# A change to a kernel

A Trainium2 kernel in Tile for eight cores. Each change is traced through the code before it is run; then its result is given, and at the end why.

## The inputs

From the reference program:

~~~python
D_MODEL = 2048
BATCH = 1
SEQ = 256
DEPTH = 1
MIX_WIDTH = D_MODEL
ATTN_WIDTH = MIX_WIDTH // 2
N_ATTN_HEADS = 8
HEAD_DIM = ATTN_WIDTH // N_ATTN_HEADS
ROT_DIM = HEAD_DIM // 4
ROPE_THETA = 500000.0
MOBA_BLOCK = 256
MOBA_TOPK = 3
Q_CHUNK = 32
REC_WIDTH = MIX_WIDTH - ATTN_WIDTH
N_REC_BLOCKS = 16
REC_BLOCK_DIM = REC_WIDTH // N_REC_BLOCKS
CONV_WIDTH = 4
RGLRU_C = 8.0
IN_COLS = 3 * ATTN_WIDTH + 2 * REC_WIDTH
D_FF = ((8 * D_MODEL // 3 + 127) // 128) * 128
FFN_HALF = 0.5
EPS = 1e-6
kernel_name = "macaron_moba_rglru_hybrid_layer"
_drawn_inputs = setup_float32
def setup_float32(seed: int = 0) -> dict:
    key = jax.random.key(0)
    ks = jax.random.split(key, 32)
    f32 = jnp.float32
    L = DEPTH
    def nrm(k, shape, scale):
        return jax.random.normal(k, shape, f32) * scale
    def gain(k, n):
        return 1.0 + 0.05 * jax.random.normal(k, (L, n), f32)
    a0 = jax.random.uniform(ks[13], (L, REC_WIDTH), f32, 0.9, 0.999)
    return {
        "x": nrm(ks[0], (BATCH, SEQ, D_MODEL), 1.0),
        "ffn1_pre_g": gain(ks[1], D_MODEL),
        "ffn1_w_gate_up": nrm(ks[2], (L, D_MODEL, 2 * D_FF), D_MODEL ** -0.5),
        "ffn1_w_down": nrm(ks[3], (L, D_FF, D_MODEL), D_FF ** -0.5),
        "ffn1_post_g": gain(ks[4], D_MODEL),
        "mix_pre_g": gain(ks[5], D_MODEL),
        "w_in": nrm(ks[6], (L, D_MODEL, IN_COLS), D_MODEL ** -0.5),
        "conv_w": nrm(ks[7], (L, CONV_WIDTH, REC_WIDTH), CONV_WIDTH ** -0.5),
        "conv_b": nrm(ks[8], (L, REC_WIDTH), 0.01),
        "rg_w_a": nrm(ks[9], (L, N_REC_BLOCKS, REC_BLOCK_DIM, REC_BLOCK_DIM), REC_BLOCK_DIM ** -0.5),
        "rg_b_a": nrm(ks[10], (L, REC_WIDTH), 0.01),
        "rg_w_x": nrm(ks[11], (L, N_REC_BLOCKS, REC_BLOCK_DIM, REC_BLOCK_DIM), REC_BLOCK_DIM ** -0.5),
        "rg_b_x": nrm(ks[12], (L, REC_WIDTH), 0.01),
        "rg_lambda": jnp.log(a0) - jnp.log1p(-a0),
        "attn_out_g": gain(ks[14], ATTN_WIDTH),
        "rec_out_g": gain(ks[15], REC_WIDTH),
        "w_out": nrm(ks[16], (L, MIX_WIDTH, D_MODEL), MIX_WIDTH ** -0.5),
        "mix_post_g": gain(ks[17], D_MODEL),
        "ffn2_pre_g": gain(ks[18], D_MODEL),
        "ffn2_w_gate_up": nrm(ks[19], (L, D_MODEL, 2 * D_FF), D_MODEL ** -0.5),
        "ffn2_w_down": nrm(ks[20], (L, D_FF, D_MODEL), D_FF ** -0.5),
        "ffn2_post_g": gain(ks[21], D_MODEL),
    }
def setup_float32(seed=0):
    import zlib
    import numpy as np
    out = dict(_drawn_inputs(seed))
    spreads = {}
    factors = {'conv_b': 3.109, 'rg_b_a': 42.243, 'rg_b_x': 26.089, 'ffn2_post_g': 3.493}
    for name, (base, spread) in spreads.items():
        noise = np.random.default_rng([zlib.crc32(name.encode()), seed]).standard_normal(out[name].shape)
        drawn = base * np.exp(spread * noise) if base else spread * noise
        out[name] = __import__('jax').numpy.asarray(drawn.astype(out[name].dtype))
    for name, factor in factors.items():
        out[name] = (out[name] * factor).astype(out[name].dtype)
    return out
def setup_inputs():
    return {k: jnp.asarray(v).astype(jnp.bfloat16) for k, v in setup_float32(0).items()}
~~~

## The kernel

This version passes the check below. Lines that stand in the diff are not repeated here, as marked.

~~~python
import numpy as np
import ml_dtypes
from contextlib import ExitStack
import concourse.bass as bass
from concourse import mybir
C8 = ("core_a", "core_b", "hbm")
BF = mybir.dt.bfloat16
F32 = mybir.dt.float32
I32 = mybir.dt.int32
# ... lines 10 to 15 stand in the diff
    return {
        "ffn1_w_down": (None, C8, None),
        "ffn2_w_down": (None, C8, None),
        "w_out": (None, None, C8),
        "conv_w": (None, None, C8),
        "conv_b": (None, C8),
        "rg_w_a": (None, C8, None, None),
        "rg_b_a": (None, C8),
        "rg_w_x": (None, C8, None, None),
        "rg_b_x": (None, C8),
        "rg_lambda": (None, C8),
        "attn_out_g": (None, C8),
# ... lines 28 to 34 stand in the diff
    for m in range(16):
# ... lines 36 to 63 stand in the diff
        sp = es.enter_context(tc.sbuf_pool(name="scr", bufs=2))
        pp = es.enter_context(tc.psum_pool(name="ps", bufs=1))
        ep = tc.alloc_tile_pool(name="early", bufs=1)
        def bank(dt=F32):
            return pp.tile([128, 512 if dt == F32 else 1024], dt, tag="b", bufs=6, name="bk")
# ... lines 69 to 85 stand in the diff
        warm = ep.tile([128, 512], BF, name="warm")
# ... lines 87 to 92 stand in the diff
        Y.dma_start(xt[0][:, 0:1024], x0[0:128, 0:1024])
        Y.dma_start(vg[:], vec("ffn1_pre_g"))
        Y.dma_start(xt[0][:, 1024:2048], x0[0:128, 1024:2048])
        GU = {1: [], 2: []}
        def load_gu(n, k):
            W = ins[f"ffn{n}_w_gate_up"][0].rearrange("(k p) (t c) -> p k t c", p=128, t=2)
# ... lines 99 to 161 stand in the diff
        hAB = [ap.tile([128, 8, 16, 16], BF, name=f"hAB{h}") for h in range(2)]
        mg = two([128, 8, 258], BF, "mg")
        yr = two([128, 256], BF, "yr")
        fin = [hAB[h][:].rearrange("p r k a -> p r (k a)") for h in range(2)]
        shared = [t[:] for hh in recv for t in hh]
        shared += [t[:] for l in (mg, yr, hAB) for t in l]
        cc = es.enter_context(tc.collective(replica_groups=GROUPS, shared_outs=shared, sems=20))
        nsem = [0]
        def xfer(out, in_, **kw):
            s = cc.sems[nsem[0]]
            nsem[0] += 1
            inc = cc.remote_dma_broadcast_einops(out, in_, remote_sem=s, **kw)
            cc.wait_inc(s, inc, acquire=[out])
        A2A = "R (S a) f -> S (R a) f"
        def newton(v, shape, pool, tag, iters=2):
            y = pool.tile(shape, F32, tag=tag + "y", name="rsy")
            t = pool.tile(shape, F32, tag=tag + "t", name="rst")
            V.tensor_scalar(y.bitcast(I32)[:], v.bitcast(I32)[:], -0.5, 1597463007.0, ALU.mult, ALU.add)
            for _ in range(iters):
                V.tensor_tensor(t[:], y[:], y[:], ALU.mult)
                V.scalar_tensor_tensor(t[:], t[:], -0.5, v[:], ALU.mult, ALU.mult)
                V.scalar_tensor_tensor(y[:], t[:], 1.5, y[:], ALU.add, ALU.mult)
# ... lines 184 to 190 stand in the diff
        wps = bank()
        for _ in range(7):
            T.matmul(wps[:], warm[:, 0:128], warm[:], start=True, stop=True)
        hT = [ep.tile([128, 16, 128], BF, name=f"hT1_{h}") for h in range(2)]
        g1 = cp.tile([128, 16], F32, name="g1")
        def x_in(h, q):
            tp = sbank(BF)
            for k in range(4):
                kk = 4 * q + k
                T.transpose(tp[:, 128 * k:128 * k + 128], xt[h][:, 128 * kk:128 * kk + 128], ident[:])
            V.tensor_tensor(
                hT[h][:, 4 * q:4 * q + 4, :], tp[:, 0:512].rearrange("p (k t) -> p k t", k=4),
                g1[:, 4 * q:4 * q + 4].unsqueeze(2).broadcast_to([128, 4, 128]), ALU.mult)
        vps = sbank(BF)
        T.transpose(vps[:, 0:16], vg[:], ident[0:16, 0:16])
        V.tensor_copy(g1[:], vps[:, 0:16])
        for q in range(4):
            x_in(0, q)
        def gu_mm(w, hsrc, k, banks):
            st, en = k == 0, k == 15
            b0, b1, b2 = banks
            plan = []
            for t in range(2):
# ... lines 214 to 234 stand in the diff
                    if cols == 256:
                        V.tensor_tensor(gs.rearrange("p (j t) -> p j t", j=2), g.rearrange("p (j t) -> p j t", j=2),
                                        rbc[0:parts].unsqueeze(1).broadcast_to([parts, 2, 128]), ALU.mult)
# ... lines 238 to 283 stand in the diff
            S.activation(sq2[:], xnew[:].rearrange("p k a -> p (k a)"), ACT.Square)
# ... lines 285 to 291 stand in the diff
            yield
        def ffn1_norm(h):
            ps = sbank()
            for k in range(16):
# ... lines 296 to 389 stand in the diff
        n1 = ffn1_norm(1)
        ep.release()
        mp = tc.alloc_tile_pool(name="mix", bufs=2, reuse_waits="tile")
        xrb = mp.tile([128, 260], BF, bufs=1, name="xrb")
        V.memset(xrb[:, 0:3], 0.0)
        hrec = mp.tile([128, 256], F32, bufs=1, name="hrec")
        qk, vt = [], []
        v3 = lambda o: o.rearrange("p (r a) -> p r a", r=8)
        def proj(h, s, out):
            for k in range(16):
                T.matmul(v3(out), win[s][:, k, :], hAB[h][:, :, k, :], start=k == 0, stop=k == 15)
        def mixer(h):
            t0 = 128 * h
            msg = ap.tile([128, 258], BF, name=f"msg{h}")
            bx = bank()
            proj(h, 3, bx[:, 0:128])
            S.copy(xrb[:, 3 + t0:3 + t0 + 128], bx[:, 0:128])
            yield
            bqk = bank()
            proj(h, 0, bqk[:, 0:128])
            bc = bank()
            for j in range(4):
                T.matmul(bc[:, 0:128], cdg[:, j, :], xrb[:, t0 + j:t0 + j + 128], start=j == 0, stop=j == 3)
            xcb = mp.tile([128, 128], BF, tag="xcb", name="xcb")
            S.activation(xcb[:], bc[:, 0:128], ACT.Identity, bias=cbias)
            xc = mp.tile([128, 128], F32, tag="xc", name="xc")
            V.tensor_scalar(xc[:], bc[:, 0:128], cbias, None, ALU.add)
            proj(h, 1, bqk[:, 128:256])
# ... lines 418 to 423 stand in the diff
            tr = mp.tile([128, 2, 128], F32, tag="tr", name="tr")
            for i in range(2):
                S.activation(tr[:, i, :], bgt[:, 128 * i:128 * i + 128], ACT.Tanh, scale=0.5, bias=bh[:, i:i + 1])
            tv = mp.tile([128, 128], F32, tag="tv", name="tv")
            av = mp.tile([128, 128], F32, tag="av", name="av")
# ... lines 429 to 454 stand in the diff
                T.matmul(bs[:, 0:128], qkb[:, 0, :], qk[0][:, 1, :], start=True, stop=True)
            T.matmul(bs[:, t0:t0 + 128], ident[:], mask, start=True, stop=False)
            T.matmul(bs[:, t0:t0 + 128], qkb[:, 0, :], qkb[:, 1, :], start=False, stop=True)
            sc = 128.0 ** -0.5
            mx = mp.tile([128, 4], F32, tag="mx", name="mx")
            V.tensor_reduce(mx[:, 0:1], bs[:, 0:nk], AX.X, ALU.max)
# ... lines 461 to 489 stand in the diff
            sqr = mp.tile([128, 128], BF, tag="sqr", name="sqr")
            S.activation(sqr[:], rc[:], ACT.Square)
            V.tensor_scalar(msg[:, 128:256], rc[:], grc, None, ALU.mult)
            bo = bank()
            for b in range(h + 1):
                T.matmul(bo[:, 0:128], vt[b][:], pT[:, 128 * b:128 * b + 128], start=b == 0, stop=b == h)
# ... lines 496 to 501 stand in the diff
            V.tensor_copy(msg[:, 256:258], st[:, 0:2])
            xfer(mg[h][:], msg[:], repeat="R p f -> S p R f")
            yield
        def out_proj(h):
            bo = bank()
            for i in range(2):
                for r in range(8):
                    T.matmul(bo[:, 256 * i:256 * i + 256], mg[h][:, r, 128 * i:128 * i + 128], wout[:, 8 * i + r, :],
# ... lines 510 to 517 stand in the diff
            V.scalar_tensor_tensor(yb[:], bo[:, 256:512], ry[:, 1:2], ya[:], ALU.mult, ALU.add)
# ... lines 519 to 535 stand in the diff
        next(n0)
        next(n0)
        next(n0)
        out_proj(1)
        n1 = mix_norm(1)
        hid2 = []
        for h in range(2):
            bks = [bank() for _ in range(3)]
            for k in range(16):
                for f in gu_mm(GU[2][k], hAB[h][:, :, k, :], k, bks):
# ... lines 546 to 601 stand in the diff
~~~

## The check

Each version is built for the chip and then run in the instruction-level simulator with its race detector on. The run must end, and the outputs must be finite and agree with the reference within bounds. A version can fail by a data race, a semaphore race, a deadlock, NaN or inf, wrong values, a read of memory that it has not written, or a refusal by the build. The simulator fills memory that was never written with NaN and refuses most reads of bytes that still belong to an earlier tile. Tile gives a tile its slot at its first write; tiles of one tag take their slots in the order in which the code first writes them, while other ready work may be reordered; a deadlock over slots is found when the kernel is built.

## Change 1, to the kernel above

~~~diff
--- before.py
+++ after.py
@@ -10,6 +10,7 @@
 ACT = mybir.ActivationFunctionType
 ALU = mybir.AluOpType
 AX = mybir.AxisListType
+ENG = mybir.EngineType
 EPS = 1e-6
 GROUPS = [list(range(8))]
 def input_shard_spec():
@@ -28,7 +29,7 @@
         "rec_out_g": (None, C8),
     }
 def _consts():
-    cb = np.zeros((128, 512), np.float32)
+    cb = np.zeros((128, 576), np.float32)
     cb[:, 0:128] = 1.0 / 2048
     q = np.arange(128)
     cb[:, 128:256] = np.where(q[None, :] > q[:, None], -1e30, 0.0)
@@ -36,28 +37,29 @@
         cb[m + 16, 256 + m] = -1.0
         cb[m, 256 + 16 + m] = 1.0
     for p in range(128):
-        cb[p, 288 + p % 16] = 0.5
-    cb[:, 336] = 1.0 / 1024
-    cf = np.zeros((128, 768), np.float32)
+        cb[p, 288 + p % 16] = 1.0
+        cb[p, 304 + 8 * (p % 16) + 7] = 1.0
+    for c in range(8):
+        cb[c, 440 + c:568:8] = 1.0
+    cb[:, 570] = 1.0 / 1024
+    cs = np.zeros((32, 512), np.float32)
     inv = 500000.0 ** (-np.arange(0, 32, 2, dtype=np.float32) / np.float32(32))
     ang = np.arange(256, dtype=np.float32)[None, :] * inv.astype(np.float32)[:, None]
-    cf[0:32, 0:256] = np.concatenate([np.cos(ang), np.cos(ang)], 0)
-    cf[0:32, 256:512] = np.concatenate([np.sin(ang), np.sin(ang)], 0)
-    t = np.arange(128) % 16
-    cf[:, 512:640] = (t[:, None] == t[None, :]) / 2048.0
-    cf[:, 640:768] = 1.0
-    cb[:, 304:320] = cb[:, 288:304]
-    cb[:, 288:304] = 0.0
-    return cb.astype(ml_dtypes.bfloat16), cf
+    cs[:, 0:256] = np.concatenate([np.cos(ang), np.cos(ang)], 0)
+    cs[:, 256:512] = np.concatenate([np.sin(ang), np.sin(ang)], 0)
+    t = np.arange(128) // 8
+    ct = ((t[:, None] == t[None, :]) / 2048.0).astype(np.float32)
+    return cb.astype(ml_dtypes.bfloat16), cs, ct
 def kernel(tc, ins, outs):
     nc = tc.nc
     V, S, T, G, Y = nc.vector, nc.scalar, nc.tensor, nc.gpsimd, nc.sync
     pid = nc.sync.partition_id()
-    cb_np, cf_np = _consts()
+    cb_np, cs_np, ct_np = _consts()
     cb_d = nc.inline_tensor(cb_np, name="cbf16")
-    cf_d = nc.inline_tensor(cf_np, name="cf32")
+    cs_d = nc.inline_tensor(cs_np, name="cossin")
+    ct_d = nc.inline_tensor(ct_np, name="ctok")
     with ExitStack() as es:
-        es.enter_context(tc.manual_schedule(engines={mybir.EngineType.PE}))
+        es.enter_context(tc.manual_schedule(engines={ENG.PE, ENG.Activation, ENG.DVE, ENG.Pool}))
         wp = es.enter_context(tc.sbuf_pool(name="wts", bufs=1))
         cp = es.enter_context(tc.sbuf_pool(name="cst", bufs=1))
         ap = es.enter_context(tc.sbuf_pool(name="act", bufs=1))
@@ -69,17 +71,20 @@
         def sbank(dt=F32):
             return pp.tile([128, 512 if dt == F32 else 1024], dt, tag="s", bufs=2, name="sbk")
         dmas = []
-        def wload(out, in_):
+        def wload(out, in_, depth=3):
             d = Y.dma_start(out, in_)
-            if len(dmas) >= 3:
+            if len(dmas) >= depth:
                 tc.add_manual_dep(
-                    d.ins, dmas[-3].ins.name,
+                    d.ins, dmas[-depth].ins.name,
                     mybir.DependencyInfo(mybir.DependencyClass.Sync, mybir.DependencyReason.DATA),
                     reason="few loads in flight",
                 )
             dmas.append(d)
             return d
+        def lnexp_tables():
+            S.add_instruction(mybir.InstLoadActFuncSet(name=nc.get_next_instruction_name(), ins=[], outs=[], act_func_set_id=6))
         vec = lambda n: ins[n].rearrange("o (k p) -> (o k) p", p=128)
+        lnexp_tables()
         ident = cp.tile([128, 128], BF, name="ident")
         G.memset(ident[:], 0.0)
         G.affine_select(ident[:], ident[:], pattern=[[-1, 128]], compare_op=ALU.not_equal, fill=1.0, base=0, channel_multiplier=1)
@@ -87,6 +92,11 @@
         V.memset(warm[:], 0.0)
         epst = cp.tile([128, 1], F32, name="epst")
         V.memset(epst[:], EPS)
+        dumt = cp.tile([128, 1], F32, name="dumt")
+        onef = cp.tile([128, 128], F32, name="onef")
+        V.memset(onef[:], 1.0)
+        def touch(f):
+            S.activation(dumt[:], epst[:], f)
         xt = [ep.tile([128, 2048], BF, tag="xt", bufs=2, name="xt") for h in range(2)]
         x0 = ins["x"][0]
         vg = cp.tile([16, 128], BF, name="vg1")
@@ -99,63 +109,59 @@
             w = wp.tile([128, 2, 688], BF, tag="wgu", bufs=16, name="wgu")
             wload(w[:], W[:, k, :, bass.ds(pid * 688, 688)])
             GU[n].append(w)
-        KW = [128, 128, 128, 128, 112, 128]
-        wd = [wp.tile([128, 6, 512], BF, name=f"wd{c}") for c in range(4)]
-        for c in range(4):
-            G.memset(wd[c][64:128, 5, :], 0.0)
+        wd = [wp.tile([128, 5, 512], BF, name=f"wd{c}") for c in range(4)]
+        wdt = wp.tile([48, 2048], BF, name="wdt")
         def load_d(n):
             W = ins[f"ffn{n}_w_down"][0]
+            wload(wdt[:], W[640:688, :])
             for c in range(4):
-                cs = slice(512 * c, 512 * c + 512)
-                wload(wd[c][:, 0:4, :], W[0:512, cs].rearrange("(j p) f -> p j f", p=128))
-                wload(wd[c][0:112, 4, :], W[512:624, cs])
-                wload(wd[c][0:64, 5, :], W[624:688, cs])
+                wload(wd[c][:], W[0:640, 512 * c:512 * c + 512].rearrange("(j p) f -> p j f", p=128))
         load_gu(1, 0)
         load_gu(1, 1)
         wload(xt[1][:], x0[128:256, :])
         for k in range(2, 16):
             load_gu(1, k)
         load_d(1)
-        xo = cp.tile([32, 2048], BF, name="xo")
-        for h in range(2):
-            wload(xo[16 * h:16 * h + 16, :], x0[bass.ds(pid * 16 + 128 * h, 16), :])
         win = [wp.tile([128, 16, 128], BF, name=f"win{s}") for s in range(5)]
         WI = ins["w_in"][0].rearrange("(k p) (s c) -> p k s c", p=128, s=5)
-        for s in (3, 0, 1, 4, 2):
+        xo = cp.tile([32, 2048], BF, name="xo")
+        for i, s in enumerate((3, 0, 1, 4, 2)):
             for b in range(2):
                 wload(win[s][:, 8 * b:8 * b + 8], WI[:, 8 * b:8 * b + 8, s, bass.ds(pid * 128, 128)])
+            if i == 0:
+                for h in range(2):
+                    wload(xo[16 * h:16 * h + 16, :], x0[bass.ds(pid * 16 + 128 * h, 16), :], 4)
         wout = wp.tile([128, 16, 256], BF, name="wout")
         WO = ins["w_out"][0].rearrange("(k p) c -> p k c", p=128)
         for b in range(4):
             wload(wout[:, 4 * b:4 * b + 4], WO[:, 4 * b:4 * b + 4])
-        cf = cp.tile([128, 768], F32, name="cf")
-        cb = cp.tile([128, 512], BF, name="cb")
+        cb = cp.tile([128, 576], BF, name="cb")
+        cs = cp.tile([32, 512], F32, name="cs")
+        ct = cp.tile([128, 128], F32, name="ct")
         par = cp.tile([128, 128], BF, name="par")
         G.memset(par[:], 0.0)
         wab = cp.tile([128, 2, 128], BF, name="wab")
         G.memset(wab[:], 0.0)
-        G.dma_start(cf[:], cf_d[:, :])
-        G.dma_start(cb[:], cb_d[:, :])
         for i, n in enumerate(["ffn1_post_g", "mix_pre_g", "mix_post_g", "ffn2_pre_g"]):
             G.dma_start(par[16 * i:16 * i + 16, :], vec(n))
         G.dma_start(par[80:84, :], ins["conv_w"][0])
         for i, n in enumerate(["conv_b", "rg_b_a", "rg_b_x", "rg_lambda", "attn_out_g", "rec_out_g"]):
             G.dma_start(par[84 + i:85 + i, :], ins[n][:, :])
+        G.dma_start(cb[:], cb_d[:, :])
         for i, n in enumerate(["rg_w_a", "rg_w_x"]):
             for b in range(2):
                 G.dma_start(wab[64 * b:64 * b + 64, i, 64 * b:64 * b + 64], ins[n][0, b])
-        gfin = cp.tile([128, 256], BF, name="gfin")
-        for c in range(8):
-            G.dma_start(gfin[16 * c:16 * c + 16, :],
-                        ins["ffn2_post_g"][:, 256 * c:256 * c + 256].broadcast_to([16, 256]))
+        G.dma_start(cs[:], cs_d[:, :])
+        G.dma_start(ct[:], ct_d[:, :])
+        gf8 = cp.tile([8, 256], BF, name="gf8")
+        G.dma_start(gf8[:], ins["ffn2_post_g"].rearrange("o (c f) -> (o c) f", c=8))
         ones = cb[:, 0:128]
         mask = cb[:, 128:256]
         rotm = cb[0:32, 256:288]
-        sel = cb[:, 304:320]
-        selL = cb[:, 304:336]
-        selR = cb[:, 288:320]
-        onec = cb[:, 336:337]
-        onef = cf[:, 640:768]
+        sel = cb[:, 288:304]
+        spread = lambda c: cb[:, 311 - c - 7:439 - c - 7]
+        rep8 = cb[0:8, 440:568]
+        onec = cb[:, 570:571]
         def two(shape, dt, name):
             return [ap.tile(shape, dt, name=f"{name}{h}") for h in range(2)]
         recv = [[ap.tile([128, 1024], BF, name=f"rv{h}{c}") for c in range(2)] for h in range(2)]
@@ -184,7 +190,6 @@
             return y
         def act_rsqrt(src, shape, tag, scale=1.0):
             l = sp.tile(shape, F32, tag=tag, name="lnt")
-            S.add_instruction(mybir.InstLoadActFuncSet(name=nc.get_next_instruction_name(), ins=[], outs=[], act_func_set_id=6))
             S.activation(l[:], src, ACT.Ln, scale=scale, bias=epst[:])
             S.activation(l[:], l[:], ACT.Exp, scale=-0.5)
             return l
@@ -214,21 +219,18 @@
                 for j in range(4):
                     o = 256 * t + 128 * (j % 2)
                     plan.append(((b0, b1)[j // 2][:, o:o + 128], w[:, t, 128 * j:128 * j + 128], t == 0 and j % 2 == 0))
-            plan.append((b2[0:112, 0:128], w[:, 0, 512:624], True))
-            plan.append((b2[0:112, 128:256], w[:, 1, 512:624], False))
+            plan.append((b2[:, 0:128], w[:, 0, 512:640], True))
+            plan.append((b2[:, 128:256], w[:, 1, 512:640], False))
             return [(lambda o=o, lw=lw, f=f: T.matmul(o, lw, hsrc, start=st and f, stop=en, skip_group_check=True))
                     for o, lw, f in plan]
         def gu_tail(ws, hsrc, bk):
-            return [(lambda k=k, t=t: T.matmul(bk[64 * t:64 * t + 64, 256:384], ws[k][:, t, 624:688], hsrc(k), start=False,
+            return [(lambda k=k, t=t: T.matmul(bk[64 * t:64 * t + 48, 256:384], ws[k][:, t, 640:688], hsrc(k), start=False,
                                                stop=k == 15, skip_group_check=True, tile_position=(0, 64 * t)))
                     for k in range(16) for t in range(2)]
-        def ffn_evict(n, h, banks, rbc):
+        def ffn_evict(h, banks, rbc):
             b0, b1, b2 = banks
             hid = ap.tile([128, 6, 128], BF, tag=f"hid{h}", name="hid")
-            V.memset(hid[64:128, 5, :], 0.0)
             def glu(g, u, out, parts, cols, mid=None):
-                th = sp.tile([128, 256], F32, tag="th", bufs=3, name="th")
-                th = th[0:parts, 0:cols]
                 if rbc is not None:
                     gs = sp.tile([128, 256], F32, tag="gs", bufs=3, name="gs")
                     gs = gs[0:parts, 0:cols]
@@ -238,46 +240,61 @@
                     else:
                         V.tensor_tensor(gs, g, rbc[0:parts], ALU.mult)
                     g = gs
-                S.activation(th, g, ACT.Tanh, scale=0.5)
-                m = th if mid is None else mid
-                V.scalar_tensor_tensor(m, th, 1.0, g, ALU.add, ALU.mult)
-                V.tensor_tensor(out, m, u, ALU.mult)
-            for bi, bk in ((0, b0), (1, b1)):
-                glu(bk[:, 0:256], bk[:, 256:512], hid[:, 2 * bi:2 * bi + 2, :].rearrange("p j t -> p (j t)"), 128, 256)
-            glu(b2[0:112, 0:128], b2[0:112, 128:256], hid[0:112, 4, :], 112, 128)
+                if mid is None:
+                    th = sp.tile([128, 256], F32, tag="th", bufs=3, name="th")
+                    mid = th[0:parts, 0:cols]
+                S.activation(mid, g, ACT.Silu)
+                yield
+                V.tensor_tensor(out, mid, u, ALU.mult)
+                yield
             th2 = sp.tile([128, 128], F32, tag="th2", bufs=1, name="th2")
-            glu(b2[0:64, 256:384], b2[64:128, 256:384], hid[0:64, 5, :], 64, 128, th2[64:128, :])
+            gl = [glu(bk[:, 0:256], bk[:, 256:512], hid[:, 2 * bi:2 * bi + 2, :].rearrange("p j t -> p (j t)"), 128, 256)
+                  for bi, bk in ((0, b0), (1, b1))]
+            gl.append(glu(b2[:, 0:128], b2[:, 128:256], hid[:, 4, :], 128, 128))
+            gl.append(glu(b2[0:48, 256:384], b2[64:112, 256:384], hid[0:48, 5, :], 48, 128, th2[64:112, :]))
+            next(gl[0])
+            for i in range(4):
+                if i < 3:
+                    next(gl[i + 1])
+                next(gl[i])
             return hid
         parts = {}
-        def down(n, h, hid, c, scale, insert=None):
+        def down(h, hid, c, scale, insert=None, act=True):
             if c % 2 == 0:
                 parts[h] = sp.tile([128, 1024], BF, tag="part", bufs=3, name="part")
             bk = bank()
             for j in range(6):
-                kw = KW[j]
-                T.matmul(bk[:], hid[0:kw, j, :], wd[c][0:kw, j, :], start=j == 0, stop=j == 5)
+                if j < 5:
+                    T.matmul(bk[:], hid[:, j, :], wd[c][:, j, :], start=j == 0, stop=False)
+                else:
+                    T.matmul(bk[:], hid[0:48, 5, :], wdt[:, 512 * c:512 * c + 512], start=False, stop=True)
                 if insert and j == 2:
                     insert()
             o = parts[h][:, 512 * (c % 2):512 * (c % 2) + 512]
-            if c % 2 == 0:
+            if not (act and c % 2 == 1):
                 V.tensor_scalar(o, bk[:], scale if scale is not None else 1.0, None, ALU.mult)
             else:
                 S.activation(o, bk[:], ACT.Copy, scale=scale if scale is not None else 1.0)
+            if c % 2 == 1:
                 xfer(recv[h][c // 2][:], parts[h][:], rearrange=A2A)
         bck = lambda t: t[:].unsqueeze(1).broadcast_to([128, 16, 16])
         bca = lambda col: col.unsqueeze(2).broadcast_to([128, 16, 16])
-        def stats(sq):
+        def stats(sq, pool_pow):
             ps = sbank()
             for k in range(16):
                 T.matmul(ps[:, 0:16], ones, sq[:, 16 * k:16 * k + 16], start=k == 0, stop=k == 15)
-            return act_rsqrt(ps[:, 0:16], [128, 16], "lnn")
-        def norm_chain(fps, fview, gview, oview, gpre, xres, xnew, hout):
+            if not pool_pow:
+                return act_rsqrt(ps[:, 0:16], [128, 16], "lnn")
+            l = sp.tile([128, 16], F32, tag="lnn", name="lnt")
+            V.tensor_scalar(l[:], ps[:, 0:16], EPS, None, ALU.add)
+            return newton(l, [128, 16], sp, "nn")
+        def norm_chain(fps, fview, gview, oview, gpre, xres, xnew, hout, pool_pow):
             sq = sp.tile([128, 256], BF, tag="sq", name="sq")
             S.activation(sq[:], fps, ACT.Square)
             fg = sp.tile([128, 16, 16], F32, tag="fg", name="fg")
             V.tensor_tensor(oview(fg), fview, gview, ALU.mult)
             yield
-            r = stats(sq)
+            r = stats(sq, pool_pow)
             V.tensor_tensor(fg[:], fg[:], bck(r), ALU.mult)
             V.tensor_tensor(xnew[:], fg[:], xres[:], ALU.add)
             sq2 = sp.tile([128, 256], BF, tag="sq", name="sq")
@@ -285,7 +302,7 @@
             hg = sp.tile([128, 16, 16], F32, tag="hg", bufs=1, name="hg")
             V.tensor_tensor(hg[:], xnew[:], bca(gpre), ALU.mult)
             yield
-            r2 = stats(sq2)
+            r2 = stats(sq2, pool_pow)
             hm = sp.tile([128, 16, 16], BF, tag="hm", name="hm")
             V.tensor_tensor(hm[:], hg[:], bck(r2), ALU.mult)
             xfer(hout[:], hm[:], repeat="R p k a -> S p R k a")
@@ -296,94 +313,114 @@
                 T.matmul(ps[:, 16 * k:16 * k + 16], recv[h][k // 8][:, 128 * (k % 8):128 * (k % 8) + 128], sel,
                          start=True, stop=True)
             yield from norm_chain(ps[:, 0:256], ps[:, 0:256].rearrange("p (k a) -> p k a", k=16), bca(gpost1[:]),
-                                  lambda t: t[:], gmixpre, xres_[h], x1[h], hAB[h])
+                                  lambda t: t[:], gmixpre, xres_[h], x1[h], hAB[h], h == 1)
         def mix_norm(h):
             jr = lambda v: v.rearrange("p (r j) a -> p j r a", j=2)
             ps = sbank()
             for j in range(2):
                 T.matmul(ps[:, 128 * j:128 * j + 128], yr[h][:, 128 * j:128 * j + 128], ident[:], start=True, stop=True)
             yield from norm_chain(ps[:, 0:256], ps[:, 0:256].rearrange("p (j r a) -> p j r a", j=2, r=8), jr(bca(gmixpost)),
-                                  lambda t: jr(t[:]), g2pre, x1[h], x2[h], hAB[h])
+                                  lambda t: jr(t[:]), g2pre, x1[h], x2[h], hAB[h], False)
+        rtok, rbc = [], []
+        def x_stats(h):
+            ssq = sp.tile([128, 2], F32, tag="ssq", name="ssq")
+            junk = sp.tile([128, 1024], BF, tag="part", bufs=3, name="junk")
+            for i in range(2):
+                S.activation(junk[:], xt[h][:, 1024 * i:1024 * i + 1024], ACT.Square, accum_out=ssq[:, i:i + 1])
+            l = sp.tile([128, 1], F32, tag="ssl", name="ssl")
+            S.activation(l[:], ssq[:, 0:1], ACT.Identity, bias=ssq[:, 1:2])
+            r = cp.tile([128, 1], F32, name=f"rtok{h}")
+            S.activation(r[:], l[:], ACT.Ln, scale=1.0 / 2048, bias=epst[:])
+            S.activation(r[:], r[:], ACT.Exp, scale=-0.5)
+            dg = sp.tile([128, 128], F32, tag="dg", name="dg")
+            S.activation(dg[:], ident[:], ACT.Copy, scale=r[:])
+            rtok.append(r)
+            yield
+            ps = sbank()
+            T.matmul(ps[:, 0:128], onef[:], dg[:], start=True, stop=True)
+            rb = cp.tile([128, 128], F32, name=f"rbc{h}")
+            V.tensor_copy(rb[:], ps[:, 0:128])
+            rbc.append(rb)
+            yield
+        prm = cp.tile([128, 128], F32, name="prm")
+        gpost1 = cp.tile([128, 16], F32, name="gpost1")
+        spm = cp.tile([128, 4], F32, name="spm")
+        m4 = cp.tile([128, 1], F32, name="m4")
+        bh = cp.tile([128, 2], F32, name="bh")
+        cdg = cp.tile([128, 4, 128], BF, name="cdg")
+        gfin = cp.tile([128, 256], F32, name="gfin")
+        xres_ = [cp.tile([128, 16, 16], F32, name=f"xres{h}") for h in range(2)]
+        gmixpre, gmixpost, g2pre = prm[:, 16:32], prm[:, 32:48], prm[:, 48:64]
+        cbias, gat, grc = prm[:, 84:85], prm[:, 88:89], prm[:, 89:90]
+        def params():
+            pps = sbank(BF)
+            T.transpose(pps[:, 0:128], par[:], ident[:])
+            V.tensor_copy(prm[:], pps[:, 0:128])
+            lam = prm[:, 87:88]
+            V.tensor_scalar(spm[:, 0:1], lam, -1.0, None, ALU.mult)
+            V.tensor_tensor(spm[:, 1:2], spm[:, 0:1], lam, ALU.min)
+            S.activation(spm[:, 1:2], spm[:, 1:2], ACT.Exp)
+            S.activation(spm[:, 2:3], spm[:, 1:2], ACT.Ln, bias=1.0)
+            touch(ACT.Silu)
+            V.tensor_scalar(spm[:, 0:1], spm[:, 0:1], 0.0, None, ALU.max)
+            V.tensor_scalar(gpost1[:], prm[:, 0:16], 0.5, None, ALU.mult)
+            V.tensor_scalar(bh[:], prm[:, 85:87], 0.5, None, ALU.mult)
+            for j in range(4):
+                V.tensor_scalar(cdg[:, j, :], ident[:], prm[:, 80 + j:81 + j], None, ALU.mult)
+            V.tensor_tensor(spm[:, 0:1], spm[:, 0:1], spm[:, 2:3], ALU.add)
+            V.tensor_scalar(m4[:], spm[:, 0:1], -4.0, None, ALU.mult)
         gub = [[bank() for _ in range(3)] for _ in range(2)]
         lag = []
+        def fill(n):
+            for f in lag[:n]:
+                f()
+            del lag[:n]
+        xs0 = x_stats(0)
+        next(xs0)
         for k in range(16):
             for f in gu_mm(GU[1][k], hT[0][:, k, :], k, gub[0]):
                 f()
             if 2 <= k < 6:
                 x_in(1, k - 2)
+            if k == 6:
+                xs1 = x_stats(1)
+                next(xs1)
+                next(xs0)
+            if k == 10:
+                next(xs1)
+            if k == 13:
+                params()
             lag += gu_mm(GU[1][k], hT[1][:, k, :], k, gub[1])
             if k >= 4:
-                for f in lag[:7]:
-                    f()
-                del lag[:7]
+                fill(7)
         lag += gu_tail(GU[1], lambda k: hT[1][:, k, :], gub[1][2])
         for f in gu_tail(GU[1], lambda k: hT[0][:, k, :], gub[0][2]):
             f()
-        rtok, rbc = [], []
-        for h in range(2):
-            ssq = sp.tile([128, 2], F32, tag="ssq", name="ssq")
-            junk = sp.tile([128, 1024], BF, tag="part", bufs=3, name="junk")
-            for i in range(2):
-                S.activation(junk[:], xt[h][:, 1024 * i:1024 * i + 1024], ACT.Square, accum_out=ssq[:, i:i + 1])
-            V.tensor_tensor(ssq[:, 0:1], ssq[:, 0:1], ssq[:, 1:2], ALU.add)
-            r = cp.tile([128, 1], F32, name=f"rtok{h}")
-            S.activation(r[:], ssq[:, 0:1], ACT.Ln, scale=1.0 / 2048, bias=epst[:])
-            S.activation(r[:], r[:], ACT.Exp, scale=-0.5)
-            dg = sp.tile([128, 128], F32, tag="dg", name="dg")
-            V.tensor_scalar(dg[:], ident[:], r[:], None, ALU.mult)
-            ps = sbank()
-            T.matmul(ps[:, 0:128], onef, dg[:], start=True, stop=True)
-            rb = cp.tile([128, 128], F32, name=f"rbc{h}")
-            V.tensor_copy(rb[:], ps[:, 0:128])
-            rtok.append(r)
-            rbc.append(rb)
-        pps = sbank(BF)
-        T.transpose(pps[:, 0:128], par[:], ident[:])
-        prm = cp.tile([128, 128], F32, name="prm")
-        V.tensor_copy(prm[:], pps[:, 0:128])
-        gpost1 = cp.tile([128, 16], F32, name="gpost1")
-        V.tensor_scalar(gpost1[:], prm[:, 0:16], 0.5, None, ALU.mult)
-        gmixpre, gmixpost, g2pre = prm[:, 16:32], prm[:, 32:48], prm[:, 48:64]
-        lam = prm[:, 87:88]
-        spm = cp.tile([128, 4], F32, name="spm")
-        V.tensor_scalar(spm[:, 0:1], lam, -1.0, None, ALU.mult)
-        V.tensor_tensor(spm[:, 1:2], spm[:, 0:1], lam, ALU.min)
-        V.tensor_scalar(spm[:, 0:1], spm[:, 0:1], 0.0, None, ALU.max)
-        S.activation(spm[:, 1:2], spm[:, 1:2], ACT.Exp)
-        S.activation(spm[:, 2:3], spm[:, 1:2], ACT.Ln, bias=1.0)
-        V.tensor_tensor(spm[:, 0:1], spm[:, 0:1], spm[:, 2:3], ALU.add)
-        m4 = cp.tile([128, 1], F32, name="m4")
-        V.tensor_scalar(m4[:], spm[:, 0:1], -4.0, None, ALU.mult)
-        bh = cp.tile([128, 2], F32, name="bh")
-        V.tensor_scalar(bh[:], prm[:, 85:87], 0.5, None, ALU.mult)
-        cbias, gat, grc = prm[:, 84:85], prm[:, 88:89], prm[:, 89:90]
-        cdg = cp.tile([128, 4, 128], BF, name="cdg")
-        for j in range(4):
-            V.tensor_scalar(cdg[:, j, :], ident[:], prm[:, 80 + j:81 + j], None, ALU.mult)
-        hid = [ffn_evict(1, 0, gub[0], rbc[0][:])]
-        for f in lag[:34]:
-            f()
-        del lag[:34]
-        for c in range(4):
-            down(1, 0, hid[0], c, rtok[0][:])
-            n = 8 if c < 3 else len(lag)
-            for f in lag[:n]:
-                f()
-            del lag[:n]
-        hid.append(ffn_evict(1, 1, gub[1], rbc[1][:]))
-        xps = sbank(BF)
-        for k in range(16):
-            T.transpose(xps[:, 32 * k:32 * k + 32], xo[:, 128 * k:128 * k + 128], ident[0:32, 0:32])
-        xres_ = [cp.tile([128, 16, 16], F32, name=f"xres{h}") for h in range(2)]
-        for h in range(2):
-            V.tensor_copy(xres_[h][:], xps[:, 0:512].rearrange("p (k a) -> p k a", k=16)[:, :, 16 * h:16 * h + 16])
+        hid = [ffn_evict(0, gub[0], rbc[0][:])]
+        fill(36)
+        down(0, hid[0], 0, rtok[0][:])
+        fill(24)
+        down(0, hid[0], 1, rtok[0][:])
+        fill(len(lag))
+        hid.append(ffn_evict(1, gub[1], rbc[1][:]))
+        lnexp_tables()
+        down(0, hid[0], 2, rtok[0][:])
+        down(0, hid[0], 3, rtok[0][:])
         x1 = [cp.tile([128, 16, 16], F32, name=f"x1_{h}") for h in range(2)]
         x2 = [cp.tile([128, 16, 16], F32, name=f"x2_{h}") for h in range(2)]
+        def own_x():
+            xps = sbank(BF)
+            for k in range(16):
+                T.transpose(xps[:, 32 * k:32 * k + 32], xo[:, 128 * k:128 * k + 128], ident[0:32, 0:32])
+            for h in range(2):
+                V.tensor_copy(xres_[h][:], xps[:, 0:512].rearrange("p (k a) -> p k a", k=16)[:, :, 16 * h:16 * h + 16])
         n0 = ffn1_norm(0)
-        down(1, 1, hid[1], 0, rtok[1][:])
-        down(1, 1, hid[1], 1, rtok[1][:], lambda: next(n0))
-        down(1, 1, hid[1], 2, rtok[1][:], lambda: next(n0))
-        down(1, 1, hid[1], 3, rtok[1][:], lambda: next(n0))
+        own_x_n0 = lambda: (own_x(), next(n0))
+        down(1, hid[1], 0, rtok[1][:])
+        down(1, hid[1], 1, rtok[1][:], own_x_n0)
+        down(1, hid[1], 2, rtok[1][:], lambda: next(n0))
+        down(1, hid[1], 3, rtok[1][:], lambda: next(n0))
+        touch(ACT.Exp)
         for k in range(16):
             load_gu(2, k)
         load_d(2)
@@ -418,6 +455,10 @@
             qkb = mp.tile([128, 2, 128], BF, bufs=1, name=f"qk{h}")
             S.copy(qkb[:].rearrange("p s t -> p (s t)"), bqk[:, 0:256])
             qk.append(qkb)
+            cos = cs[:, t0:t0 + 128].unsqueeze(1).broadcast_to([32, 2, 128])
+            sin = cs[:, 256 + t0:256 + t0 + 128].unsqueeze(1).broadcast_to([32, 2, 128])
+            ro = mp.tile([32, 2, 2, 128], F32, tag="ro", bufs=1, name="ro")
+            V.tensor_tensor(ro[:, 0], bqk[0:32, 0:256].rearrange("p (s t) -> p s t", s=2), cos, ALU.mult)
             bgt = bank()
             for i in range(2):
                 T.matmul(bgt[:, 128 * i:128 * i + 128], wab[:, i, :], xcb[:], start=True, stop=True)
@@ -429,26 +470,23 @@
             S.activation(tv[:], tr[:, 0, :], ACT.Tanh, scale=m4[:], bias=m4[:])
             S.activation(av[:], tr[:, 0, :], ACT.Exp, scale=m4[:], bias=m4[:])
             yield
-            cos = cf[0:32, t0:t0 + 128].unsqueeze(1).broadcast_to([32, 2, 128])
-            sin = cf[0:32, 256 + t0:256 + t0 + 128].unsqueeze(1).broadcast_to([32, 2, 128])
             bg = bank()
+            T.matmul(bg[0:32, 256:512], rotm, qkb[0:32].rearrange("p s t -> p (s t)"), start=True, stop=True)
+            V.tensor_tensor(ro[:, 1], bg[0:32, 256:512].rearrange("p (s t) -> p s t", s=2), sin, ALU.mult)
+            V.tensor_tensor(qkb[0:32], ro[:, 0], ro[:, 1], ALU.add)
             proj(h, 4, bg[:, 0:128])
-            T.matmul(bgt[0:32, 256:512], rotm, qkb[0:32].rearrange("p s t -> p (s t)"), start=True, stop=True)
-            ro = mp.tile([32, 2, 2, 128], F32, tag="ro", bufs=1, name="ro")
-            V.tensor_tensor(ro[:, 0], bqk[0:32, 0:256].rearrange("p (s t) -> p s t", s=2), cos, ALU.mult)
-            V.tensor_tensor(ro[:, 1], bgt[0:32, 256:512].rearrange("p (s t) -> p s t", s=2), sin, ALU.mult)
-            V.tensor_tensor(qkb[0:32], ro[:, 0], ro[:, 1], ALU.add)
             gr = mp.tile([128, 128], F32, tag="gr", name="gr")
             S.copy(gr[:], bg[:, 0:128])
             gq = mp.tile([128, 128], F32, tag="gq", name="gq")
             G.tensor_tensor(gq[:], gr[:], gr[:], ALU.mult)
             G.tensor_scalar(gq[:], gq[:], 0.044715, 1.0, ALU.mult, ALU.add)
             G.tensor_tensor(gq[:], gq[:], gr[:], ALU.mult)
-            yield
-            bv = bank()
-            proj(h, 2, bv[:, 0:128])
-            vT = mp.tile([128, 128], BF, tag="vT", name="vT")
-            S.copy(vT[:], bv[:, 0:128])
+            w2 = mp.tile([128, 128], F32, tag="w2", name="w2")
+            V.scalar_tensor_tensor(w2[:], tv[:], -1.0, tv[:], ALU.add, ALU.mult)
+            uv = mp.tile([128, 128], F32, tag="uv", name="uv")
+            V.scalar_tensor_tensor(uv[:], tr[:, 1, :], 1.0, xc[:], ALU.add, ALU.mult)
+            V.scalar_tensor_tensor(uv[:], tv[:], -0.5 * 2.0 ** 0.5, uv[:], ALU.mult, ALU.mult)
+            yield
             nk = 128 * (h + 1)
             bs = bank()
             if h == 1:
@@ -461,29 +499,28 @@
             V.tensor_scalar(mx[:, 1:2], mx[:, 0:1], -sc, None, ALU.mult)
             pf = mp.tile([128, 256], F32, tag="pf", bufs=1, name="pf")
             S.activation(pf[:, 0:nk], bs[:, 0:nk], ACT.Exp, scale=sc, bias=mx[:, 1:2], accum_out=mx[:, 2:3])
-            w2 = mp.tile([128, 128], F32, tag="w2", name="w2")
-            V.scalar_tensor_tensor(w2[:], tv[:], -1.0, tv[:], ALU.add, ALU.mult)
-            uv = mp.tile([128, 128], F32, tag="uv", name="uv")
-            V.scalar_tensor_tensor(uv[:], tr[:, 1, :], 1.0, xc[:], ALU.add, ALU.mult)
-            V.scalar_tensor_tensor(uv[:], tv[:], -0.5 * 2.0 ** 0.5, uv[:], ALU.mult, ALU.mult)
-            yield
+            rm = newton(w2, [128, 128], mp, "rm")
+            V.tensor_tensor(uv[:], uv[:], rm[:], ALU.mult)
+            bv = bank()
+            proj(h, 2, bv[:, 0:128])
+            vT = mp.tile([128, 128], BF, tag="vT", name="vT")
+            S.copy(vT[:], bv[:, 0:128])
+            V.reciprocal(mx[:, 3:4], mx[:, 2:3])
+            pb = mp.tile([128, 256], BF, tag="pb", name="pb")
+            V.tensor_scalar(pb[:, 0:nk], pf[:, 0:nk], mx[:, 3:4], None, ALU.mult)
+            V.tensor_tensor_scan(hrec[:, t0:t0 + 128], av[:], uv[:], 0.0 if h == 0 else hrec[:, t0 - 1:t0], ALU.mult, ALU.add)
+            S.activation(gq[:], gq[:], ACT.Tanh, scale=0.7978845608028654)
+            yield
+            bt = bank(BF)
+            for b in range(h + 1):
+                T.transpose(bt[:, 128 * b:128 * b + 128], pb[:, 128 * b:128 * b + 128], ident[:])
+            pT = mp.tile([128, 256], BF, tag="pT", name="pT")
+            S.copy(pT[:, 0:nk], bt[:, 0:nk])
             bvt = sbank(BF)
             T.transpose(bvt[:, 0:128], vT[:], ident[:])
             vb = mp.tile([128, 128], BF, bufs=1, name=f"v{h}")
             V.tensor_copy(vb[:], bvt[:, 0:128])
             vt.append(vb)
-            V.reciprocal(mx[:, 3:4], mx[:, 2:3])
-            pb = mp.tile([128, 256], BF, tag="pb", name="pb")
-            V.tensor_scalar(pb[:, 0:nk], pf[:, 0:nk], mx[:, 3:4], None, ALU.mult)
-            bt = bank(BF)
-            for b in range(h + 1):
-                T.transpose(bt[:, 128 * b:128 * b + 128], pb[:, 128 * b:128 * b + 128], ident[:])
-            pT = mp.tile([128, 256], BF, tag="pT", name="pT")
-            S.copy(pT[:, 0:nk], bt[:, 0:nk])
-            rm = newton(w2, [128, 128], mp, "rm")
-            V.tensor_tensor(uv[:], uv[:], rm[:], ALU.mult)
-            V.tensor_tensor_scan(hrec[:, t0:t0 + 128], av[:], uv[:], 0.0 if h == 0 else hrec[:, t0 - 1:t0], ALU.mult, ALU.add)
-            S.activation(gq[:], gq[:], ACT.Tanh, scale=0.7978845608028654)
             V.scalar_tensor_tensor(gq[:], gq[:], 1.0, gr[:], ALU.add, ALU.mult)
             rc = mp.tile([128, 128], F32, tag="rc", name="rc")
             V.scalar_tensor_tensor(rc[:], gq[:], 0.5, hrec[:, t0:t0 + 128], ALU.mult, ALU.mult)
@@ -496,6 +533,7 @@
             sqa = mp.tile([128, 128], BF, tag="sqr", name="sqa")
             S.activation(sqa[:], bo[:, 0:128], ACT.Square)
             V.tensor_scalar(msg[:, 0:128], bo[:, 0:128], gat, None, ALU.mult)
+            yield
             st = sbank()
             T.matmul(st[:, 0:1], sqa[:], onec, start=True, stop=True)
             T.matmul(st[:, 1:2], sqr[:], onec, start=True, stop=True)
@@ -510,8 +548,7 @@
                              start=r == 0, stop=r == 7)
             tot = mp.tile([128, 2], F32, tag="tot", name="tot")
             V.tensor_reduce(tot[:], mg[h][:, :, 256:258].rearrange("p r s -> p s r"), AX.X, ALU.add)
-            V.tensor_scalar(tot[:], tot[:], EPS, None, ALU.add)
-            ry = newton(tot, [128, 2], mp, "ry")
+            ry = act_rsqrt(tot[:], [128, 2], "ry")
             ya = mp.tile([128, 256], F32, tag="ya", bufs=1, name="ya")
             S.activation(ya[:], bo[:, 0:256], ACT.Copy, scale=ry[:, 0:1])
             yb = mp.tile([128, 256], BF, tag="yb", name="yb")
@@ -519,17 +556,20 @@
             xfer(yr[h][:], yb[:], rearrange=A2A)
         m0, m1 = mixer(0), mixer(1)
         next(m0)
-        next(n1)
         next(m0)
         next(n1)
         next(m0)
         next(n1)
         next(m0)
         next(m0)
+        next(n1)
+        next(m0)
         next(m1)
         next(m1)
         next(m1)
         next(m1)
+        next(m1)
+        lnexp_tables()
         out_proj(0)
         next(m1)
         n0 = mix_norm(0)
@@ -546,56 +586,58 @@
                     f()
                 if h == 0 and k in (3, 5, 7):
                     next(n1)
+                if h == 0 and k == 8:
+                    touch(ACT.Silu)
             for f in gu_tail(GU[2], lambda k: hAB[h][:, :, k, :], bks[2]):
                 f()
-            hid2.append(ffn_evict(2, h, bks, None))
+            hid2.append(ffn_evict(h, bks, None))
+        lnexp_tables()
         mp.release()
         fp = es.enter_context(tc.sbuf_pool(name="fin", bufs=2, reuse_waits="tile"))
+        gps = sbank()
+        T.matmul(gps[:, 0:256], rep8, gf8[:], start=True, stop=True)
+        V.tensor_scalar(gfin[:], gps[:, 0:256], 0.5, None, ALU.mult)
         xf = []
         for h in range(2):
-            xz = fp.tile([128, 16, 48], BF, tag="xz", name="xz")
-            V.memset(xz[:], 0.0)
-            V.tensor_copy(xz[:, :, 16:32], x2[h][:])
+            xz = fp.tile([128, 16, 136], BF, tag="xz", bufs=1, name="xz")
+            if h == 0:
+                G.memset(xz[:], 0.0)
+            G.tensor_copy(xz[:].rearrange("p k (a c) -> p k a c", c=8)[:, :, 0:16, 7], x2[h][:])
             ps = sbank()
-            for k in range(16):
-                cg, kk = k // 2, k % 2
-                c, e = cg // 2, cg % 2
-                T.matmul(ps[32 * c:32 * c + 32, 256 * e + 128 * kk:256 * e + 128 * kk + 128],
-                         xz[:, k, 16 * (1 - e):16 * (1 - e) + 32], ident[:], start=True, stop=True, tile_position=(0, 32 * c))
-            t = fp.tile([128, 256], F32, tag="xft", name="xft")
-            S.copy(t[:], ps[:, 0:256])
+            for kk in range(2):
+                for c in range(8):
+                    T.matmul(ps[:, 128 * kk:128 * kk + 128], xz[:, 2 * c + kk, 7 - c:135 - c], ident[:],
+                             start=c == 0, stop=c == 7)
             xq = fp.tile([128, 256], F32, tag="xfs", name="xfs")
-            V.tensor_tensor(xq[:], ps[:, 256:512], t[:], ALU.add)
+            S.copy(xq[:], ps[:, 0:256])
             xf.append(xq)
         def finish(h):
             bf_ = bank()
-            for c in range(4):
-                for e in range(2):
-                    cg = 2 * c + e
-                    T.matmul(bf_[32 * c:32 * c + 32, 0:256], (selL, selR)[e], recv[h][cg // 4][:, 256 * (cg % 4):256 * (cg % 4) + 256],
-                             start=e == 0, stop=e == 1, tile_position=(0, 32 * c))
+            for c in range(8):
+                T.matmul(bf_[:, 0:256], spread(c), recv[h][c // 4][:, 256 * (c % 4):256 * (c % 4) + 256],
+                         start=c == 0, stop=c == 7)
             jk = fp.tile([128, 256], BF, tag="jk", name="jk")
             fs = fp.tile([128, 1], F32, tag="fs", name="fs")
             S.activation(jk[:], bf_[:, 0:256], ACT.Square, accum_out=fs[:])
             fg = fp.tile([128, 256], F32, tag="fgf", name="fgf")
-            V.scalar_tensor_tensor(fg[:], bf_[:, 0:256], 0.5, gfin[:], ALU.mult, ALU.mult)
+            V.tensor_tensor(fg[:], bf_[:, 0:256], gfin[:], ALU.mult)
             yield
             bst = sbank()
-            T.matmul(bst[:, 0:1], cf[:, 512:640], fs[:], start=True, stop=True)
+            T.matmul(bst[:, 0:1], ct[:], fs[:], start=True, stop=True)
             rf = act_rsqrt(bst[:, 0:1], [128, 1], "lnf")
             ob = fp.tile([128, 256], BF, tag="ob", name="ob")
             V.scalar_tensor_tensor(ob[:], fg[:], rf[:], xf[h][:], ALU.mult, ALU.add)
             xfer(fin[h], ob[:], repeat="R p f -> S p R f")
-            od = outs[0][0][128 * h:128 * h + 128].rearrange("(r a) (c f) -> c a r f", r=8, c=8)
-            for c in range(8):
-                (nc.sync if c % 2 == 0 else nc.scalar).dma_start(od[c], fin[h][16 * c:16 * c + 16, :, :])
+            od = outs[0][0][128 * h:128 * h + 128].rearrange("(r a) (c f) -> (a c) r f", r=8, c=8)
+            for i in range(2):
+                (nc.sync, nc.scalar)[i if h else 0].dma_start(od[:, 4 * i:4 * i + 4], fin[h][:, 4 * i:4 * i + 4, :])
             yield
         for c in range(4):
-            down(2, 0, hid2[0], c, None)
+            down(0, hid2[0], c, None)
         f0 = finish(0)
-        down(2, 1, hid2[1], 0, None)
-        down(2, 1, hid2[1], 1, None, lambda: next(f0))
-        down(2, 1, hid2[1], 2, None, lambda: next(f0))
-        down(2, 1, hid2[1], 3, None)
+        down(1, hid2[1], 0, None)
+        down(1, hid2[1], 1, None, lambda: next(f0))
+        down(1, hid2[1], 2, None, lambda: next(f0))
+        down(1, hid2[1], 3, None)
         for _ in finish(1):
             pass
~~~

### Trace

1. The diff, in order.
   - `_consts`: cb grows to 576 columns (sel 288:304, a spread strip from 304, rep8 at 440:568, onec at 570). cf is split into cs and ct.
   - `manual_schedule` adds ACT, DVE and Pool. `wload` gains `depth`. `lnexp_tables`, `touch` and dumt are new, and onef is now a tile of its own.
   - wd becomes five slices plus `wdt` [48, 2048]; the memsets of wd go. xo loads later, and gf8 replaces the DMA into gfin.
   - `gu_mm`, `gu_tail` and `ffn_evict` split columns as 640 + 48, with Silu in staggered generators and no memset of hid. `down` uses wdt.
   - `stats` gains a Newton path. `x_stats`, `params` and `own_x` are moved into functions.
   - The mixer reorders rotation, gate, v and softmax and gains a yield; the `next` sequence changes.
   - The tail has new xz tiles (bufs=1), spread matmuls, gfin from rep8, and output in `(a c)` row order.

2. Does the 640 + 48 split write and read the same bytes? `b2[:, 0:128]` takes w columns 512:640, with start on t=0, k=0; that clears the bits of all four quadrants of the bank. The tail writes `bk[64 * t:64 * t + 48, 256:384]` with start=False. At t=0 that is partitions 0:48, at t=1 64:112. Its first write per column overwrites and later ones add, by the Trainium skill's PSUM page. `ffn_evict` reads b2[0:48] and b2[64:112], and th2[64:112] is the Silu output. The product reads th2 and u, both starting at partition 64, and writes hid[0:48, 5, :]. `down` reads `hid[0:48, 5, :]` against `wdt` (48 rows, W[640:688]), so the missing memset leaves no unwritten byte in the product.

3. Are the scales consistent? Before, `(tanh + 1) * g * u` was twice Silu(g)*u, undone by 0.5 in sel. Now it is Silu(g)*u with sel = 1.0. gfin carries the 0.5 that `finish` used to apply. Consistent.

4. Do the glu generators clash over slots? gs and th have 3 buffers. The order is gl0 Silu, gl1 Silu, gl0 product, gl2 Silu, gl1 product, gl3 Silu, gl2 product, gl3 product. At most two th tiles are live, and th2 is separate. Closed.

5. Are the new names written before their first read? `next(xs0)` writes rtok0 and dg. At k=6 `next(xs1)` writes rtok1, then `next(xs0)` writes rbc0; k=10 writes rbc1; k=13 runs `params`, which writes prm, gpost1, bh, cdg and m4. `ffn_evict(0, ...)` reads rbc[0] after the loop. `own_x` writes xres_ before the first `next(n0)` in the same lambda. Closed.

6. Do the banks lock up under fixed order? gub holds all six "b" slots. `ffn_evict(0)` frees three before `down(0, ..., 0)` takes one and c=1 another. The remaining `lag` is emitted before `ffn_evict(1)`, and c=2 and 3 follow. Each deferred matmul is traced when it is called, and in the order just traced no instruction needs a bank that only a later instruction frees. Closed.

7. Does the generator count fit? The mixer yields six times: after xrb, av, uv, the gate tanh, msg[:, 0:128] and xfer. m0 gets six `next` calls; m1 gets five, then one after `out_proj(0)`. n1 gets three, which is its yield count. Closed.

8. Does the rotation in bg collide? rotm writes bg[0:32, 256:512], V reads it, then `proj(h, 4, bg[:, 0:128])` writes other columns of that bank. The first_mm clears only bits, and Tile serialises two engines on one bank. qkb[0:32] is overwritten after the rotm matmul read it. All five proj reads of hAB still precede the msg that peers need. Closed.

9. Newton for h=1: l is ps plus EPS in fp32 [128, 16], with tags nny and nnt, used as elsewhere. `act_rsqrt(tot[:], ...)` adds EPS by its bias. Closed.

10. The xz tiles. `xz = fp.tile([128, 16, 136], BF, tag="xz", bufs=1, name="xz")` runs for h=0 and h=1, so two tiles share one slot. `if h == 0: G.memset(xz[:], 0.0)`. The copy then writes `[:, :, 0:16, 7]`, element 8a+7 for a = 0..15, which is 16 of 136 per k.
   - h=0: the memset covers all 136 columns, and the copy replaces 16. Matmul c=0 reads 7:135, c=7 reads 0:128. Every byte was written under this tile.
   - h=1: a new tile takes the same slot after the h=0 matmuls release it. Its only write is the copy to 7, 15, ..., 127. Matmul c=0 reads 7:135, so 8..14 and the rest between are not written by this tile; c=7 reads 0:128, with 0..6 likewise.
   Could another line write those bytes under the second tile? Between `fp.tile` and the matmul there is only the copy. The zeros there belong to the h=0 tile. The check refuses most reads of bytes that still belong to an earlier tile. The read comes on every schedule, at the first of the sixteen matmuls for h=1.

11. The spread strip. Ones stand at 304 + 8a + 7 = 311 + 8a. `spread = lambda c: cb[:, 311 - c - 7:439 - c - 7]` starts at 304 - c. So a lands on output row 311 + 8a - (304 - c) = 8a + c + 7, while gfin, xq and the output use row 8a + c.
   - c=0: a=0 goes to row 7, where c=7 belongs.
   - c=1: the slice 303:431 takes sel's column 303 into row 0, and a=15 would be row 128, outside.
   - c=7: the slice 297:425 takes seven sel columns into rows 0..6.
   xz with slice `7 - c` gives 8a + c correctly, so the two disagree. The final FFN term would be mixed over blocks: finite but wrong.

12. The rest of the tail: rep8 has ones at [c, 440 + c + 8a], so gps row 8a + c is gf8 row c. `ct` groups p // 8, matching that row order. The od view `(a c) r f` agrees too.

13. Ranking. Two faults are certain by the printed lines: the h=1 xz read of the h=0 tile's bytes, and the shifted spread strip. On PE the xz matmuls precede the `finish` matmuls, and a wrong value shows only when outputs are compared after the run. The refused read stops the run earlier. The forecast is a failure by a read of another tile's leftover bytes, with wrong values behind it.

Verdict before the run: it reads memory that it has not written, or goes out of bounds (chance of passing: 3 in 100).

### Result

The version read memory that it had not written, or went out of bounds.

~~~text
concourse.bass_interp.WorkerFailure: Worker process crashed during simulation: 1 (exit code 1), 2 (exit code 1), 3 (exit code 1), 4 (exit code 1), 5 (exit code 1), 6 (exit code 1), 7 (exit code 1)
Worker 1 raised RuntimeError: Attempt to read data for sbuf tensor xz_2061 (id: 224) accessed memory that's potentially conflicting with
- xz_2039 (line 602, id: 222)
(The other workers' errors are in this exception's `raised`, and on stderr.)
~~~

## Trying a fix

Step 10 found it: xz_2061 is the h=1 tile, and xz_2039 the h=0 tile whose bytes its matmul reads. The repair needs one zeroed tile across both halves; hoisting keeps the single memset. Step 11's spread must start at 311 - c, so it is mended too.

~~~diff
--- before.py
+++ after.py
@@ -160,5 +160,5 @@
         rotm = cb[0:32, 256:288]
         sel = cb[:, 288:304]
-        spread = lambda c: cb[:, 311 - c - 7:439 - c - 7]
+        spread = lambda c: cb[:, 311 - c:439 - c]
         rep8 = cb[0:8, 440:568]
         onec = cb[:, 570:571]
@@ -599,8 +599,7 @@
         V.tensor_scalar(gfin[:], gps[:, 0:256], 0.5, None, ALU.mult)
         xf = []
+        xz = fp.tile([128, 16, 136], BF, tag="xz", bufs=1, name="xz")
+        G.memset(xz[:], 0.0)
         for h in range(2):
-            xz = fp.tile([128, 16, 136], BF, tag="xz", bufs=1, name="xz")
-            if h == 0:
-                G.memset(xz[:], 0.0)
             G.tensor_copy(xz[:].rearrange("p k (a c) -> p k a c", c=8)[:, :, 0:16, 7], x2[h][:])
             ps = sbank()
~~~

One tile owns all 136 columns; the h=1 copy replaces exactly the sixteen elements per k that h=0 wrote, after the h=0 matmuls by a tracked wait. The spread slices now cover 304:439 at most, clear of sel and rep8, and put a on row 8a + c. Space is unchanged. The risk is a fault elsewhere that the stopped run hid, in values or in a race; the other steps make that unlikely. Chance of passing: 85 in 100.

The patched version passed the check.

The pass confirms the two hunks together; neither was run alone, so no run shows the wrong values that the old `spread` slices would give, and the patched version was not run on a chip. The hoisted tile cures the ownership fault: the h=1 matmuls now read zeros of their own tile. The try says that the repair needs one zeroed tile across both halves; a memset of each half's tile, as before the change, would also have given the h=1 matmuls bytes of their own. The hoist gives up no part of the change: one buffer and one memset remain, and the h=1 copy had to wait for the h=0 matmuls with `bufs=1` already.

## Why change 1 failed

The rule is the stated check's: most reads of bytes that still belong to an earlier tile are refused, whatever values they hold, and this matmul's read of xz is one. Before the change `V.memset(xz[:], 0.0)` ran for each h, so each tile's bytes were its own before a matmul read them.

On a chip this fault alone would likely do no harm (not run). The slot has its own tag and one buffer, so the zeros would remain and the copy rewrites the same 16 columns. By this fault only the checker objects. The failing version would still be wrong there through the `spread` slice.

The trace in hindsight. Step 10 decided it: the tag with one buffer, the memset only for h=0, and the strided copy as the sole write for h=1. The counts recompute: 16 of 136 elements per k, 16 matmuls per h. Step 11 holds as well: the slice that starts at 304 - c puts a on row 8a + c + 7, and the patched version's start at 311 - c gives 8a + c. No run showed those wrong values, because the read stopped the run first. In step 9, "used as elsewhere" for the tags nny and nnt rests on no printed line. The patch leaves the places traced in steps 2 to 9 as they were, so its pass is consistent with their closings.

To carry over. When a tile is created inside a loop and cleared only on the first trip, compare the elements each later trip writes with the elements it reads, because the earlier trip's zeros belong to another tile even in the same slot.
